# A change to a kernel

A Trainium2 kernel in Tile for eight cores. Each change is traced through the code before it is run; then its result is given, and at the end why.

## The inputs

From the reference program:

~~~python
D_MODEL = 2048
BATCH = 1
SEQ = 256
DEPTH = 2
CHUNK = 64
EPS = 1e-6
D_MIX = D_MODEL
D_LRU = D_MIX // 2
LRU_BLOCKS = 16
LRU_BLOCK = D_LRU // LRU_BLOCKS
CONV_WIDTH = 4
LRU_C = 8.0
HEAD_DIM = 64
N_Q_HEADS = (D_MIX - D_LRU) // HEAD_DIM
N_KV_HEADS = 2
Q_PER_KV = N_Q_HEADS // N_KV_HEADS
Q_DIM = N_Q_HEADS * HEAD_DIM
KV_DIM = N_KV_HEADS * HEAD_DIM
IN_COLS = 2 * D_LRU + Q_DIM + 2 * KV_DIM
WINDOW = 128
WINDOW_CHUNKS = WINDOW // CHUNK
S5_GROUP = 16
S5_GROUPS = D_MODEL // S5_GROUP
S5_STATE = 64
D_FF = 4 * D_MODEL
N_EVEN = (DEPTH + 1) // 2
N_ODD = DEPTH // 2
NEG_INF = -1e30
kernel_name = "hybrid_rglru_swa_sink_s5_trunk"
~~~

The reference program's inputs, by name, type and shape, before any split over the cores:

~~~text
x: bfloat16 [1, 256, 2048]
mix_norm_e: bfloat16 [1, 2048]
w_in_e: bfloat16 [1, 2048, 3328]
conv_w: bfloat16 [1, 4, 1024]
conv_b: bfloat16 [1, 1024]
lru_wa: bfloat16 [1, 16, 64, 64]
lru_ba: bfloat16 [1, 1024]
lru_wx: bfloat16 [1, 16, 64, 64]
lru_bx: bfloat16 [1, 1024]
lru_lambda: bfloat16 [1, 1024]
q_gain: bfloat16 [1, 64]
k_gain: bfloat16 [1, 64]
sinks: bfloat16 [1, 16]
w_out_e: bfloat16 [1, 2048, 2048]
mix_norm_o: bfloat16 [1, 2048]
s5_lam_re: bfloat16 [1, 128, 64]
s5_lam_im: bfloat16 [1, 128, 64]
s5_log_step: bfloat16 [1, 128]
s5_b_re: bfloat16 [1, 128, 64, 16]
s5_b_im: bfloat16 [1, 128, 64, 16]
s5_c_re: bfloat16 [1, 128, 16, 64]
s5_c_im: bfloat16 [1, 128, 16, 64]
s5_d: bfloat16 [1, 2048]
w_glu: bfloat16 [1, 2048, 4096]
ffn_norm: bfloat16 [2, 2048]
w_up: bfloat16 [2, 2048, 8192]
w_down: bfloat16 [2, 8192, 2048]
~~~

## The kernel

This version passes the check below. Parts that the changes do not touch are left out, as marked.

~~~python
import contextlib
import math
from concourse import bass, mybir
ACT = mybir.ActivationFunctionType
ALU = mybir.AluOpType
AX = mybir.AxisListType
F32 = mybir.dt.float32
BF = mybir.dt.bfloat16
FP = mybir.dt.float16
ALL = ("core_a", "core_b", "hbm")
EPS = 1e-6
T = 128
# ... lines 13 to 15 left out
RT2048 = math.sqrt(2048.0)
# ... lines 17 to 40 left out
def kernel(tc, ins, outs):
# ... lines 42 to 45 left out
    with (
# ... lines 47 to 49 left out
        tc.psum_pool(name="mm", bufs=4) as pmm,
        tc.psum_pool(name="sm", bufs=4) as psm,
    ):
# ... lines 53 to 68 stand in the diff
            @staticmethod
            def tile(shape, dt, name, tag):
                size = math.prod(shape[1:]) * (4 if dt == F32 else 2)
                if tag in ("part", "hid", "ht"):
                    return w0.tile(shape, dt, name=name, tag=tag, bufs=2)
                if tag in ("ca", "cb", "da", "db"):
                    return w0.tile(shape, dt, name=name, tag=tag, bufs=1)
                tag, bufs = ("A", 8) if size > 544 else ("H", 7) if size > 64 else ("S", 8)
                return w0.tile(shape, dt, name=name, tag=tag, bufs=bufs)
        def mmt(shape, dt=F32, name="mm"):
            return pmm.tile(shape, dt, name=name, tag="mm")
        def smt(shape, dt=F32, name="sm"):
            return psm.tile(shape, dt, name=name, tag="sm")
        def run(g):
            for _ in g:
                pass
        def weave(main, plan):
            n = 0
            for _ in main:
                n += 1
                for g in plan.get(n, ()):
                    next(g, None)
        ctx.enter_context(tc.manual_schedule())
        recv = {}
        rxg1 = cst([128, 2, 8, 256], FP, "r_xg1")
# ... lines 94 to 105 stand in the diff
            sp.dma_start(out=xt[h][:], in_=ins["x"][0, h * T:(h + 1) * T, :])
        lr = cst([16, 2, 64], BF, "lr")
        li = cst([16, 2, 64], BF, "li")
# ... lines 109 to 119 stand in the diff
        sp.dma_start(out=w_in[:, :, 0:128], in_=wsrc[:, :, bass.ds(pid * 128, 128)])
        sp.dma_start(out=w_in[:, :, 128:256], in_=wsrc[:, :, bass.ds(pid * 128 + 1024, 128)])
        sp.dma_start(out=w_in[:, :, 256:384], in_=wsrc[:, :, bass.ds(pid * 128 + 2048, 128)])
        sp.dma_start(out=w_in[:, :, 384:448], in_=wsrc[:, :, bass.ds(kv * 64 + 3072, 64)])
        sp.dma_start(out=w_in[:, :, 448:512], in_=wsrc[:, :, bass.ds(kv * 64 + 3200, 64)])
        xo = cst([128, 2, 256], BF, "xo")
        sp.dma_start(out=xo[:], in_=ins["x"][0].rearrange("(h t) d -> t h d", h=2)[:, :, bass.ds(pid * 256, 256)])
        w_out = cst([128, 16, 256], BF, "w_out")
        sp.dma_start(out=w_out[:], in_=ins["w_out_e"][0].rearrange("(k p) n -> p k n", p=128))
        paced = []
        def load(out, in_):
            d = sp.dma_start(out=out, in_=in_)
            if len(paced) >= 2:
                tc.add_manual_dep(d.ins, paced[-2].ins.name,
# ... lines 134 to 159 left out
        idf = cst([128, 128], F32, "idf")
# ... lines 161 to 163 left out
        idb = cst([128, 128], BF, "idb")
        pool.tensor_copy(idb[:], idf[:])
        onef = cst([128, 128], F32, "onef")
# ... lines 167 to 170 left out
        bx = cst([128, 16, 16], BF, "bx")
        cl = cst([128, 2, 2, 64], BF, "cl")
        dg = cst([16, 2, 16], BF, "dg")
        pool.dma_start(out=prm[4:8, :], in_=ins["conv_w"][0])
# ... lines 175 to 181 stand in the diff
        pool.dma_start(out=wa[:], in_=ins["lru_wa"][0].rearrange("b i j -> (b i) j"))
        pool.dma_start(out=wx[:], in_=ins["lru_wx"][0].rearrange("b i j -> (b i) j"))
        idh = cst([128, 128], FP, "idh")
# ... lines 185 to 191 left out
        sgn = cst([128, 1], F32, "sgn")
# ... lines 193 to 197 left out
        pool.dma_start(out=cl[:, :, 0, :], in_=ins["s5_c_re"][0].rearrange("(t g) h n -> (g h) t n", t=2))
        pool.dma_start(out=cl[:, :, 1, :], in_=ins["s5_c_im"][0].rearrange("(t g) h n -> (g h) t n", t=2))
        pool.dma_start(out=dg[:, 0, :], in_=ins["s5_d"][0].rearrange("(g p) -> g p", p=16))
# ... lines 201 to 210 stand in the diff
        rs = cst([128, 2], F32, "rs")
# ... lines 212 to 283 stand in the diff
        pool.memset(si[:], 0.0)
# ... lines 285 to 292 stand in the diff
        pool.tensor_tensor(pi[:], mag[:], sn[:, :, 33:42], ALU.mult)
        cf = cst([128, 6, 16], F32, "cf")
        nr, ni, den, t0, cr_, ci_ = (cf[:, i, :] for i in range(6))
        pool.tensor_scalar(nr, pr[:, :, 1], -1.0, None, ALU.add)
        pool.tensor_copy(ni, pi[:, :, 1])
        dve.tensor_tensor(den, LR, LR, ALU.mult)
        dve.tensor_tensor(t0, LI, LI, ALU.mult)
        dve.tensor_tensor(den, den, t0, ALU.add)
        dve.reciprocal(den, den)
        dve.tensor_scalar(den, den, 1.0 / 16, None, ALU.mult)
        pool.tensor_tensor(cr_, nr, LR, ALU.mult)
        pool.tensor_tensor(t0, ni, LI, ALU.mult)
        pool.tensor_tensor(cr_, cr_, t0, ALU.add)
        pool.tensor_tensor(cr_, cr_, den, ALU.mult)
        pool.tensor_tensor(ci_, ni, LR, ALU.mult)
        pool.tensor_tensor(t0, nr, LI, ALU.mult)
        pool.tensor_tensor(ci_, ci_, t0, ALU.subtract)
        pool.tensor_tensor(ci_, ci_, den, ALU.mult)
        er = cst([128, 16, 8], F32, "er")
        ei = cst([128, 16, 8], F32, "ei")
        et = cst([128, 16, 8], F32, "et")
        def bc8(a):
            return a.unsqueeze(2).to_broadcast([128, 16, 8])
        p7, i7 = pr[:, :, 7::-1], pi[:, :, 7::-1]
        pool.tensor_tensor(er[:], p7, bc8(cr_), ALU.mult)
        pool.tensor_tensor(et[:], i7, bc8(ci_), ALU.mult)
        pool.tensor_tensor(er[:], er[:], et[:], ALU.subtract)
        pool.tensor_tensor(ei[:], p7, bc8(ci_), ALU.mult)
        pool.tensor_tensor(et[:], i7, bc8(cr_), ALU.mult)
        pool.tensor_tensor(ei[:], ei[:], et[:], ALU.add)
        nei = cst([128, 16, 8], F32, "nei")
        pool.tensor_scalar(nei[:], ei[:], sgn[:], -1.0, ALU.mult, ALU.mult)
        psw = cst([128, 128], BF, "psw")
        pool.tensor_copy(psw[:, 0:64], idf[:, 64:128])
# ... lines 327 to 334 stand in the diff
                sh = [128, 4, 8, 16]
                eng.tensor_tensor(exa[:], p[:, gs].unsqueeze(3).to_broadcast(sh), x[:, gs].unsqueeze(2).to_broadcast(sh), ALU.mult)
# ... lines 337 to 347 stand in the diff
                    d = d.rearrange("p r f -> p (r f)")
                elif key[0] == "o":
                    d = d.bitcast(BF)
# ... lines 351 to 376 stand in the diff
                    for b in range(2):
                        bs = slice(64 * b, 64 * b + 64)
# ... lines 379 to 484 stand in the diff
                    pe.matmul(pq[h][:], hT[:, k, h * T:h * T + T], w_in[:, k, 256:512], start=k == 0, stop=k == 15)
            pbk = smt([128, 2], F32, "pbk")
            skf = cst([1, 2], F32, "skf")
            dve.tensor_copy(skf[:], sk2[:])
            pe.matmul(pbk[:], onef[0:1, :], skf[:], start=True, stop=True)
            sink = cst([128, 1], F32, "sink")
# ... lines 491 to 493 left out
            by = cst([128, 16, 16], BF, "by")
# ... lines 495 to 516 left out
            Wt = cst([128, 2, 16, 8, 16], FP, "Wt", "hT")
            W = [Wt[:, 0], Wt[:, 1]]
            bq = cst([128, 16, 128], BF, "bq", "xt0")
# ... lines 520 to 526 stand in the diff
                pool.tensor_scalar(npi[:, 1], pr[:, :, 1:9], -1.0, None, ALU.mult)
                sif = w.tile([128, 16], F32, name="sif", tag="S")
                dve.tensor_reduce(sif[:], idf[:].rearrange("p (r c) -> p c r", r=8), axis=AX.X, op=ALU.add)
# ... lines 530 to 543 left out
            def tables_pe():
                for g4 in range(4):
# ... lines 546 to 553 left out
                    for g in range(4):
                        gg = 4 * g4 + g
                        flat = exz[:, gg].rearrange("p s h -> p (s h)")
                        for s in range(8):
                            pe.matmul(ptz[:, g, 16 * s:16 * s + 16], flat[:, (7 - s) * 16:(7 - s) * 16 + 128],
                                      crn[:, gg, :], start=True, stop=True)
                    for g in range(4):
                        gg = 4 * g4 + g
# ... lines 562 to 579 stand in the diff
                xg = w.tile([128, 2, T], FP, name="xg", tag="xg")
                dve.tensor_tensor(xg[:], xT, gff[:, 2 * layer:2 * layer + 2].unsqueeze(2).to_broadcast([128, 2, T]),
                                  ALU.mult)
# ... lines 583 to 598 left out
            def ffn(h, layer, xmt, pattern):
                nm = str(layer)
                up, dn = ups[layer], dns[layer]
                XG = (rxg1[:, h] if layer else recv["xg0", h][:]).rearrange("p r (a t) -> p r a t", a=2)
                hid = w.tile([128, 8, T], FP, name="hid", tag="hid")
# ... lines 604 to 609 stand in the diff
                            pe.matmul(pu[:, m, :], up[mm_ // 2][:, k, (mm_ % 2) * 128:(mm_ % 2) * 128 + 128],
                                      XG[:, k // 2, k % 2, :], start=k == 0, stop=k == 15)
                        if b == 0 and m == 1:
                            prc = smt([128, 1], F32, "prc")
                            pe.matmul(prc[:], recv["ss" + nm, h][:], onef[0:8, 0:1], start=True, stop=True)
# ... lines 615 to 629 stand in the diff
                    pd = mmt([128, 512], F32, "pd")
                    for k in range(8):
                        pe.matmul(pd[:], hid[:, k, :], dn[n][:, k, :], start=k == 0, stop=k == 7)
                    dst, src = part[:, 512 * n:512 * n + 512], pd[:]
                    if layer == 0:
                        dst = dst.rearrange("p (o h g) -> p o g h", o=2, h=16)
                        src = src.rearrange("p (o g h) -> p o g h", o=2, h=16)
# ... lines 637 to 643 left out
                dve.tensor_tensor(own, own, xmt, ALU.add)
                send(("p" + nm, h), part[:], rearrange=pattern, **({"sizes": {"c": 16}} if "c" in pattern else {}))
# ... lines 646 to 666 stand in the diff
            G = [cst([128, 16, 17], F32, f"G{h}") for h in range(2)]
            def s5(h):
                P = recv["p0", h][:]
                Pf = P.rearrange("p s f -> p (s f)")
                pu = smt([128, 16, 16], F32, "pU")
                for g in range(16):
                    pe.matmul(pu[:, g, :], Pf[:, g::16], si[:, 112:128], start=True, stop=True)
                sq = w.tile([128, 16, 16], F32, name="usq", tag="usq")
# ... lines 675 to 750 left out
            def glu_(h):
                Z = recv["z", h][:].rearrange("p r (a t) -> p r a t", a=2)
                pgg = mmt([128, 2, T], F32, "pgg")
                pgv = mmt([128, 2, T], F32, "pgv")
                for dst, off in ((pgg, 256), (pgv, 0)):
                    for i in range(2):
                        for k in range(16):
                            pe.matmul(dst[:, i, :], glu[:, k, off + 128 * i:off + 128 * i + 128],
                                      Z[:, k // 2, k % 2, :], start=k == 0, stop=k == 15)
                        if off == 0 and i == 1:
                            break
                        yield
                    if off:
                        th = w.tile([128, 2, T], F32, name="th", tag="th")
                        act.activation(th[:], pgg[:], ACT.Tanh, scale=8.0)
                dve.scalar_tensor_tensor(th[:], th[:], 1.0, pgv[:], ALU.add, ALU.mult)
                x2 = w.tile([128, 2, T], F32, name="x2", tag="x2")
                dve.scalar_tensor_tensor(x2[:], th[:], 8.0, x1T[h][:], ALU.mult, ALU.add)
                norm_send(1, h, x2[:], xmt1[h][:], "1")
                yield
            def output(h):
# ... lines 772 to 778 left out
                dst = out[0, h * T:(h + 1) * T, :].rearrange("(c s) d -> s c d", s=8)
                for s in range(8):
# ... lines 781 to 789 stand in the diff
                n += 1
                if n <= 8 and n % 2 == 0:
# ... lines 792 to 810 stand in the diff
            weave(f11, {7: [o0]})
            run(o0)
            run(output(1))
~~~

## The check

Each version is built for the chip and then run in the instruction-level simulator with its race detector on. The run must end, and the outputs must be finite and agree with the reference within bounds. A version can fail by a data race, a semaphore race, a deadlock, NaN or inf, wrong values, a read of memory that it has not written, or a refusal by the build. The simulator fills memory that was never written with NaN and refuses most reads of bytes that still belong to an earlier tile. Tile gives a tile its slot at its first write; tiles of one tag take their slots in the order in which the code first writes them, while other ready work may be reordered; a deadlock over slots is found when the kernel is built.

## Change 1, to the kernel above

~~~diff
--- before.py
+++ after.py
@@ -53,16 +53,21 @@
         def cst(shape, dt, name, tag=None):
             return c.tile(shape, dt, name=name, tag=tag or name)
         I32 = mybir.dt.int32
-        def rsqrt(dst, x):
-            sh = list(x.shape)
-            n = math.prod(sh[1:])
-            t = wtile(sh, F32, "nt")
+        def rsqrt_steps(dst, x):
+            t = wtile(list(x.shape), F32, "nt")
             dve.tensor_scalar(dst.bitcast(I32), x.bitcast(I32), 1, -1, ALU.logical_shift_right, ALU.bitwise_xor)
+            yield
             dve.tensor_scalar(dst.bitcast(I32), dst.bitcast(I32), float(0x5f3759e0), None, ALU.add)
+            yield
             for _ in range(2):
                 dve.tensor_tensor(t[:], dst, dst, ALU.mult)
+                yield
                 dve.scalar_tensor_tensor(t[:], t[:], -0.5, x, ALU.mult, ALU.mult)
+                yield
                 dve.scalar_tensor_tensor(dst, t[:], 1.5, dst, ALU.add, ALU.mult)
+                yield
+        def rsqrt(dst, x):
+            run(rsqrt_steps(dst, x))
         def wtile(sh, dt, name):
             return w.tile(sh, dt, name=name, tag=name)
         class w:
@@ -94,12 +99,15 @@
         for h in range(2):
             ra = cst([128, 8, 256], FP, f"r_a{h}")
             rb_ = cst([128, 8, 256], FP, f"r_b{h}")
-            recv["mix", h] = recv["p0", h] = recv["p1", h] = ra
+            recv["p0", h] = recv["p1", h] = ra
             recv["xg0", h] = recv["z", h] = recv["o", h] = rb_
             recv["ss0", h] = cst([8, T], F32, f"r_ss0{h}")
             recv["su", h] = cst([128, 8, 16], F32, f"r_su{h}")
             recv["xg1", h] = rxg1[:, h]
             recv["ss1", h] = cst([8, T], F32, f"r_ss1{h}")
+        recv["lru", 0] = recv["p0", 0]
+        for h in range(2):
+            recv["att", h] = recv["p0", 1][:].rearrange("p r f -> p (r f)")[:, 1024 * h:1024 * h + 1024].rearrange("p (r t) -> p r t", r=8)
         sem_of = {k: i for i, k in enumerate(recv)}
         xt = [cst([128, 2048], BF, f"xt{h}") for h in range(2)]
         for h in range(2):
@@ -109,11 +117,13 @@
         lst = cst([16, 1], BF, "lst")
         pra = cst([16, 128], BF, "pra")
         prm = cst([16, 128], BF, "prm")
+        lmr = cst([1, 128], BF, "lmr")
         dve.memset(prm[:], 0.0)
         act.dma_start(out=lst[:], in_=ins["s5_log_step"][0, :, None])
         act.dma_start(out=pra[:], in_=ins["mix_norm_e"][0].rearrange("(k p) -> k p", p=128))
         act.dma_start(out=li[:, 0, :], in_=ins["s5_lam_im"][0])
         act.dma_start(out=lr[:, 0, :], in_=ins["s5_lam_re"][0])
+        act.dma_start(out=lmr[:], in_=ins["lru_lambda"][:, :])
         w_in = cst([128, 16, 512], BF, "w_in")
         wsrc = ins["w_in_e"][0].rearrange("(k p) n -> p k n", p=128)
         kv = pid // 4
@@ -175,7 +185,6 @@
         pool.dma_start(out=prm[8:9, :], in_=ins["conv_b"][:, :])
         pool.dma_start(out=prm[9:10, :], in_=ins["lru_ba"][:, :])
         pool.dma_start(out=prm[10:11, :], in_=ins["lru_bx"][:, :])
-        pool.dma_start(out=prm[11:12, :], in_=ins["lru_lambda"][:, :])
         pool.dma_start(out=prm[0:4, :], in_=ins["ffn_norm"].rearrange("l (i p) -> (l i) p", p=128))
         pool.dma_start(out=prm[12:13, 0:64], in_=ins["q_gain"][:, :])
         pool.dma_start(out=prm[13:14, 0:64], in_=ins["k_gain"][:, :])
@@ -201,10 +210,22 @@
         pool.dma_start(out=dg[:, 1, :], in_=ins["mix_norm_o"][0].rearrange("(g p) -> g p", p=16))
         stp = cst([16, 1], F32, "stp")
         act.activation(stp[:], lst[:], ACT.Exp)
+        spr4 = w.tile([1, 4, 128], F32, name="spr4", tag="part")
+        dve.scalar_tensor_tensor(spr4[:, 0, :], lmr[:], -1.0, lmr[:], ALU.mult, ALU.max)
+        act.activation(spr4[:, 1, :], spr4[:, 0, :], ACT.Exp, scale=-1.0)
+        act.activation(spr4[:, 2, :], spr4[:, 1, :], ACT.Ln, bias=1.0)
+        dve.tensor_scalar(spr4[:, 3, :], lmr[:], -1.0, 0.0, ALU.mult, ALU.max)
         pga = smt([128, 16], BF, "pga")
         pe.transpose(pga[:], pra[:], idb[0:16, 0:16])
         gm = cst([128, 16], F32, "gm")
         dve.tensor_copy(gm[:], pga[:])
+        dve.tensor_copy(lr[:, 1, :], lr[:, 0, :])
+        dve.tensor_copy(li[:, 1, :], li[:, 0, :])
+        aa = w.tile([16, 2, 128], F32, name="aa", tag="A")
+        lrf = w.tile([16, 2, 128], F32, name="lrf", tag="A")
+        for i, t in enumerate((lr, li)):
+            dve.tensor_scalar(aa[:, i, :], t[:].rearrange("g d n -> g (d n)"), stp[:], None, ALU.mult)
+            dve.tensor_copy(lrf[:, i, :], t[:].rearrange("g d n -> g (d n)"))
         hT = cst([128, 16, 256], FP, "hT")
         ss = cst([128, 2], F32, "ss")
         rs0 = cst([128, 2], F32, "rs0")
@@ -212,72 +233,80 @@
         junk = w.tile([128, 2048], BF, name="junk", tag="part")
         for h in range(2):
             act.activation(junk[:], xt[h][:], ACT.Square, accum_out=ss[:, h:h + 1])
+        for h in range(2):
             for q in range(4):
                 pt = smt([128, 4, T], BF, "pt")
                 for k in range(4):
                     kk = 4 * q + k
                     pe.transpose(pt[:, k, :], xt[h][:, kk * 128:kk * 128 + 128], idb[:])
-                dve.tensor_tensor(hT[:, 4 * q:4 * q + 4, h * T:h * T + T], pt[:],
-                                  gm[:, 4 * q:4 * q + 4].unsqueeze(2).to_broadcast([128, 4, T]), ALU.mult)
-        dve.tensor_copy(lr[:, 1, :], lr[:, 0, :])
-        dve.tensor_copy(li[:, 1, :], li[:, 0, :])
-        aa = w.tile([16, 2, 128], F32, name="aa", tag="A")
-        lrf = w.tile([16, 2, 128], F32, name="lrf", tag="A")
-        for i, t in enumerate((lr, li)):
-            dve.tensor_scalar(aa[:, i, :], t[:].rearrange("g d n -> g (d n)"), stp[:], None, ALU.mult)
-            dve.tensor_copy(lrf[:, i, :], t[:].rearrange("g d n -> g (d n)"))
+                if h == 1 and q % 2:
+                    for k in range(4):
+                        kk = 4 * q + k
+                        act.activation(hT[:, kk, h * T:h * T + T], pt[:, k, :], ACT.Copy, scale=gm[:, kk:kk + 1])
+                else:
+                    dve.tensor_tensor(hT[:, 4 * q:4 * q + 4, h * T:h * T + T], pt[:],
+                                      gm[:, 4 * q:4 * q + 4].unsqueeze(2).to_broadcast([128, 4, T]), ALU.mult)
+        px = mmt([128, 256], F32, "px")
+        pg = mmt([128, 256], F32, "pg")
+        pq = [mmt([128, 256], F32, "pq") for h in range(2)]
         pst = smt([128, 4, 16], F32, "pst")
         for i in range(2):
             pe.transpose(pst[:, i, :], aa[:, i, :], idf[0:16, 0:16])
             pe.transpose(pst[:, 2 + i, :], lrf[:, i, :], idf[0:16, 0:16])
+        pps = smt([128, 16], BF, "pps")
+        pe.transpose(pps[:], prm[:], idb[0:16, 0:16])
+        plm = smt([128, 1], F32, "plm")
+        pe.matmul(plm[:], spr4[:, 2, :], onef[0:1, 0:1], start=True, stop=False)
+        pe.matmul(plm[:], spr4[:, 3, :], onef[0:1, 0:1], start=False, stop=True)
+        for k in range(16):
+            pe.matmul(px[:], w_in[:, k, 0:128], hT[:, k, :], start=k == 0, stop=k == 15)
         st4 = cst([128, 4, 16], F32, "st4")
         dve.tensor_copy(st4[:], pst[:])
         AR, TH, LR, LI = (st4[:, i, :] for i in range(4))
-        dve.tensor_scalar(rs0[:], ss[:], 1.0 / 2048, EPS, ALU.mult, ALU.add)
-        rsqrt(rs[:], rs0[:])
-        prs = smt([128, 2, T], F32, "prs")
-        for h in range(2):
-            pe.matmul(prs[:, h, :], rs[:, h:h + 1].to_broadcast([128, 128]), idf[:], start=True, stop=True)
         mag = cst([128, 16, 9], F32, "mag")
         pool.tensor_tensor(mag[:], AR.unsqueeze(2).to_broadcast([128, 16, 9]),
                            iot[:, 0:9].unsqueeze(1).to_broadcast([128, 16, 9]), ALU.mult)
-        act.activation(mag[:], mag[:], ACT.Exp)
         NA = 42
         ang = w.tile([128, 16, NA], F32, name="ang", tag="part")
         tmp = w.tile([128, 16, NA], F32, name="angt", tag="part")
         thb = TH.unsqueeze(2)
+        rq = rsqrt_steps(rs[:], rs0[:])
+        dve.tensor_scalar(rs0[:], ss[:], 1.0 / 2048, EPS, ALU.mult, ALU.add)
         dve.tensor_tensor(ang[:, :, 0:33], thb.to_broadcast([128, 16, 33]),
                           r8c[:].unsqueeze(1).to_broadcast([128, 16, 33]), ALU.mult)
+        next(rq)
         dve.tensor_tensor(ang[:, :, 33:42], thb.to_broadcast([128, 16, 9]),
                           iot[:, 0:9].unsqueeze(1).to_broadcast([128, 16, 9]), ALU.mult)
+        next(rq)
         dve.tensor_scalar(tmp[:], ang[:], 1.0 / (2 * math.pi), MAGIC, ALU.mult, ALU.add)
+        next(rq)
         dve.tensor_scalar(tmp[:], tmp[:], MAGIC, None, ALU.subtract)
+        next(rq)
         dve.scalar_tensor_tensor(ang[:], tmp[:], -PI2_HI, ang[:], ALU.mult, ALU.add)
+        next(rq)
         dve.scalar_tensor_tensor(ang[:], tmp[:], -PI2_LO, ang[:], ALU.mult, ALU.add)
+        next(rq)
         dve.tensor_scalar(ang[:], ang[:], 3.1415925, -3.1415925, ALU.min, ALU.max)
-        rsb = cst([128, 256], F32, "rsb")
-        dve.tensor_copy(rsb[:], prs[:].rearrange("p h t -> p (h t)"))
-        pps = smt([128, 16], BF, "pps")
-        pe.transpose(pps[:], prm[:], idb[0:16, 0:16])
-        pc = cst([128, 16], F32, "pc")
-        dve.tensor_copy(pc[:], pps[:])
-        lam = pc[:, 11:12]
-        sp1 = cst([128, 4], F32, "sp1")
-        dve.scalar_tensor_tensor(sp1[:, 1:2], lam, -1.0, lam, ALU.mult, ALU.max)
-        act.activation(sp1[:, 2:3], sp1[:, 1:2], ACT.Exp, scale=-1.0)
-        act.activation(sp1[:, 3:4], sp1[:, 2:3], ACT.Ln, bias=1.0)
+        run(rq)
+        prs = smt([128, 2, T], F32, "prs")
+        for h in range(2):
+            pe.matmul(prs[:, h, :], rs[:, h:h + 1].to_broadcast([128, 128]), idf[:], start=True, stop=True)
         sn = cst([128, 16, NA], F32, "sn")
         cs = cst([128, 16, NA], F32, "cs")
         act.activation(sn[:], ang[:], ACT.Sin)
         act.activation(tmp[:], ang[:], ACT.Sin, scale=0.5)
-        dve.tensor_scalar(sp1[:, 0:1], lam, -1.0, 0.0, ALU.mult, ALU.max)
+        act.activation(cs[:], tmp[:], ACT.Square)
+        pc = cst([128, 16], F32, "pc")
+        dve.tensor_copy(pc[:], pps[:])
         c8 = cst([128, 2], F32, "c8")
-        dve.tensor_scalar(c8[:, 0:1], sp1[:, 0:1], sp1[:, 3:4], 4.0, ALU.add, ALU.mult)
-        dve.tensor_scalar(c8[:, 1:2], c8[:, 0:1], -1.0, None, ALU.mult)
+        dve.tensor_scalar(c8[:, 0:1], plm[:], 4.0, None, ALU.mult)
+        dve.tensor_scalar(c8[:, 1:2], plm[:], -4.0, None, ALU.mult)
         hba = cst([128, 2], F32, "hba")
         dve.tensor_scalar(hba[:], pc[:, 9:11], 0.5, None, ALU.mult)
         gff = cst([128, 4], F32, "gff")
         dve.tensor_scalar(gff[:], pc[:, 0:4], 1.0 / 16, None, ALU.mult)
+        rsb = cst([128, 256], F32, "rsb")
+        dve.tensor_copy(rsb[:], prs[:].rearrange("p h t -> p (h t)"))
         gqk = cst([64, 1], F32, "gqk")
         dve.tensor_scalar(gqk[:], pc[0:64, 12:13], pc[0:64, 13:14], 8.0, ALU.mult, ALU.mult)
         si = cst([128, 240], FP, "si")
@@ -285,8 +314,7 @@
         sel = cst([128, 2, 2, 16], FP, "sel")
         idv = idf[:].rearrange("p (i j x) -> p j i x", i=2, j=2)
         pool.tensor_scalar(sel[:], idv[:, :, :, 0:16], 1.0 / 16, None, ALU.mult)
-        pool.tensor_tensor(tmp[:], tmp[:], tmp[:], ALU.mult)
-        pool.tensor_scalar(cs[:], tmp[:], -2.0, 1.0, ALU.mult, ALU.add)
+        pool.tensor_scalar(cs[:], cs[:], -2.0, 1.0, ALU.mult, ALU.add)
         pr = cst([128, 16, 9], F32, "pr")
         pi = cst([128, 16, 9], F32, "pi")
         pool.tensor_tensor(pr[:], mag[:], cs[:, :, 33:42], ALU.mult)
@@ -327,8 +355,8 @@
         pool.tensor_copy(psw[:, 64:128], idf[:, 0:64])
         exz = rxg1[:].rearrange("p h r f -> p (h r f)").bitcast(BF)[:, 0:3840].rearrange("p (g s h) -> p g s h", g=16, s=15)
         pool.memset(exz[:, :, 8:15, :], 0.0)
-        def combine(eng, tags, dst, p, x, q, y):
-            for hf in range(4):
+        def combine(eng, tags, dst, p, x, q, y, parts):
+            for hf in parts:
                 gs = slice(4 * hf, 4 * hf + 4)
                 exa = w.tile([128, 4, 8, 16], F32, name="exa", tag=tags[0])
                 exb = w.tile([128, 4, 8, 16], F32, name="exb", tag=tags[1])
@@ -337,11 +365,11 @@
                 eng.tensor_tensor(exb[:], q[:, gs].unsqueeze(3).to_broadcast(sh), y[:, gs].unsqueeze(2).to_broadcast(sh), ALU.mult)
                 eng.tensor_tensor(dst[:, gs], exa[:], exb[:], ALU.add)
                 yield
-        with tc.collective(replica_groups=[list(range(8))], shared_outs=[rxg1[:]] + [r[:] for r in {id(r): r for k, r in recv.items() if k[0] != "xg1"}.values()],
+        with tc.collective(replica_groups=[list(range(8))], shared_outs=[rxg1[:]] + [r[:] for r in {id(r): r for k, r in recv.items() if k[0] not in ("xg1", "att")}.values()],
                            sems=len(recv)) as cc:
             def send(key, src, **pattern):
                 dst = recv[key]
-                dst = dst if key[0] == "xg1" else dst[:]
+                dst = dst if key[0] in ("xg1", "att") else dst[:]
                 sem = cc.sems[sem_of[key]]
                 d = dst
                 if key[0] == "p0":
@@ -351,26 +379,22 @@
                 inc = cc.remote_dma_broadcast_einops(d, src, remote_sem=sem, **pattern)
                 cc.wait_inc(sem, inc, acquire=[dst])
             GATHER = {"repeat": "R p f -> S p R f"}
-            px = mmt([128, 256], F32, "px")
-            pg = mmt([128, 256], F32, "pg")
-            pq = [mmt([128, 256], F32, "pq") for h in range(2)]
-            for dst, cs_ in ((px, 0), (pg, 128)):
-                for k in range(16):
-                    pe.matmul(dst[:], w_in[:, k, cs_:cs_ + 128], hT[:, k, :], start=k == 0, stop=k == 15)
-            mixed = [cst([128, 2, T], FP, f"mixed{h}") for h in range(2)]
+            for k in range(16):
+                pe.matmul(pg[:], w_in[:, k, 128:256], hT[:, k, :], start=k == 0, stop=k == 15)
+            mlru = cst([128, 256], FP, "mlru")
+            dummy = cst([1, 4], F32, "dummy")
+            dve.memset(dummy[:], 1.0)
             def lru():
                 f32t = lambda name: w.tile([128, 256], F32, name=name, tag="A")
                 xb = w.tile([128, 259], F32, name="xb", tag="A")
                 dve.memset(xb[:, 0:3], 0.0)
                 dve.tensor_tensor(xb[:, 3:259], px[:], rsb[:], ALU.mult)
-                gt = f32t("gt")
-                dve.tensor_tensor(gt[:], pg[:], rsb[:], ALU.mult)
                 xc = f32t("xc")
                 dve.tensor_scalar(xc[:], xb[:, 0:256], pc[:, 4:5], pc[:, 8:9], ALU.mult, ALU.add)
                 for k in range(1, 4):
                     dve.scalar_tensor_tensor(xc[:], xb[:, k:k + 256], pc[:, 4 + k:5 + k], xc[:],
                                              ALU.mult, ALU.add)
-                xch = cst([128, 256], FP, "xch")
+                xch = w.tile([128, 256], FP, name="xch", tag="H")
                 act.copy(xch[:], xc[:])
                 pgt = smt([128, 2, 256], F32, "pgt")
                 for i, wt in enumerate((wa, wx)):
@@ -379,106 +403,113 @@
                         pe.matmul(pgt[bs, i, :], wt[bs, :], xch[bs, :], start=True, stop=True)
                 thr, thi = f32t("thr"), f32t("thi")
                 act.activation(thr[:], pgt[:, 0, :], ACT.Tanh, bias=hba[:, 0:1], scale=0.5)
-                act.activation(thi[:], pgt[:, 1, :], ACT.Tanh, bias=hba[:, 1:2], scale=0.5)
                 a = f32t("la")
                 act.activation(a[:], thr[:], ACT.Exp, bias=c8[:, 1:2], scale=c8[:, 1:2])
+                act.activation(thi[:], pgt[:, 1, :], ACT.Tanh, bias=hba[:, 1:2], scale=0.5)
+                gt = f32t("gt")
+                dve.tensor_tensor(gt[:], pg[:], rsb[:], ALU.mult)
                 nl = f32t("nl")
                 dve.tensor_scalar(nl[:], thr[:], c8[:, 0:1], c8[:, 0:1], ALU.mult, ALU.add)
                 act.activation(nl[:], nl[:], ACT.Tanh)
                 a2 = f32t("a2")
                 act.activation(a2[:], a[:], ACT.Square)
-                dve.scalar_tensor_tensor(a2[:], a2[:], 1.0, nl[:], ALU.add, ALU.mult)
-                dve.tensor_scalar(a2[:], a2[:], 0.25, 1e-20, ALU.mult, ALU.max)
-                act.activation(a2[:], a2[:], ACT.Ln)
-                act.activation(a2[:], a2[:], ACT.Exp, scale=0.5)
-                u = f32t("lu")
-                dve.scalar_tensor_tensor(u[:], thi[:], 1.0, xc[:], ALU.add, ALU.mult)
-                dve.tensor_tensor(u[:], u[:], a2[:], ALU.mult)
-                hh = f32t("hh")
-                dve.tensor_tensor_scan(hh[:], a[:], u[:], 0.0, ALU.mult, ALU.add)
                 g2 = f32t("g2")
                 act.activation(g2[:], gt[:], ACT.Square)
+                dve.scalar_tensor_tensor(a2[:], a2[:], 1.0, nl[:], ALU.add, ALU.mult)
                 dve.tensor_scalar(g2[:], g2[:], 0.044715, 1.0, ALU.mult, ALU.add)
                 dve.tensor_tensor(g2[:], g2[:], gt[:], ALU.mult)
                 act.activation(g2[:], g2[:], ACT.Tanh, scale=math.sqrt(2.0 / math.pi))
+                act.activation(mag[:], mag[:], ACT.Exp)
+                act.activation(dummy[:, 0:1], dummy[:, 1:2], ACT.Sqrt)
+                act.activation(a2[:], a2[:], ACT.Sqrt, scale=0.25)
+                act.activation(dummy[:, 0:1], dummy[:, 1:2], ACT.Exp)
+                u = thi
+                dve.scalar_tensor_tensor(u[:], thi[:], 1.0, xc[:], ALU.add, ALU.mult)
                 dve.scalar_tensor_tensor(g2[:], g2[:], 1.0, gt[:], ALU.add, ALU.mult)
-                for h in range(2):
-                    hs = slice(h * T, h * T + T)
-                    dve.scalar_tensor_tensor(mixed[h][:, 0, :], hh[:, hs], 0.5, g2[:, hs], ALU.mult, ALU.mult)
+                dve.tensor_tensor(u[:], u[:], a2[:], ALU.mult)
+                dve.tensor_tensor_scan(nl[:], a[:], u[:], 0.0, ALU.mult, ALU.add)
+                dve.scalar_tensor_tensor(mlru[:], nl[:], 0.5, g2[:], ALU.mult, ALU.mult)
+                send(("lru", 0), mlru[:], **GATHER)
             kT = cst([64, 256], FP, "kT")
             vt = [cst([128, 64], FP, f"vt{h}") for h in range(2)]
             v2 = cst([128, 64], FP, "v2")
-            def attention(h):
-                sq = w.tile([128, 192], F32, name="asq", tag="asq")
-                act.activation(sq[:], pq[h][:, 0:192], ACT.Square, scale=rs[:, h:h + 1])
-                s3 = w.tile([128, 3], F32, name="s3", tag="s3")
-                dve.tensor_reduce(s3[:], sq[:].rearrange("p (a d) -> p a d", a=3), axis=AX.X, op=ALU.add)
-                dve.tensor_scalar(s3[:], s3[:], 64 * EPS, None, ALU.add)
-                yield
-                s3q = w.tile([128, 3], F32, name="s3q", tag="s3q")
-                rsqrt(s3q[:], s3[:])
-                dve.tensor_scalar(s3[:], s3q[:], rs[:, h:h + 1], None, ALU.mult)
-                yield
-                qk = w.tile([128, 3, 64], FP, name="qk", tag="qk")
-                dve.tensor_tensor(qk[:], pq[h][:, 0:192].rearrange("p (a d) -> p a d", a=3),
-                                  s3[:].unsqueeze(2).to_broadcast([128, 3, 64]), ALU.mult)
-                act.activation(vt[h][:], pq[h][:, 192:256], ACT.Copy, scale=rs[:, h:h + 1])
-                if h == 1:
-                    act.copy(v2[0:64], vt[1][0:64])
-                    act.copy(v2[64:128], vt[0][64:128])
-                yield
-                ptq = smt([64, 3, T], FP, "ptq")
-                for a in range(3):
-                    pe.transpose(ptq[:, a, :], qk[:, a, :], idh[:])
-                qT = w.tile([64, 2, 2, 64], FP, name="qT", tag="qT")
-                act.copy(qT[:].rearrange("d j e q -> d e j q"), ptq[:, 0:2, :].rearrange("d e (j q) -> d e j q", j=2))
-                dve.tensor_scalar(kT[:, h * T:h * T + T], ptq[:, 2, :], gqk[:], None, ALU.mult)
-                yield
-                psc = smt([128, 2, 128], F32, "psc")
-                for j in range(2):
-                    n = 2 * h + j
-                    lhs = qT[:, j].rearrange("d e q -> d (e q)")
-                    if j == 1:
-                        pe.matmul(psc[:, 1, :], lhs, kT[:, 64 * (n - 1):64 * (n + 1)], start=True, stop=True)
+            matt = cst([128, 2, T], FP, "matt")
+            def att_norm():
+                s6 = w.tile([128, 2, 3], F32, name="s6", tag="S")
+                s6q = w.tile([128, 2, 3], F32, name="s6q", tag="S")
+                for h in range(2):
+                    sq = w.tile([128, 192], F32, name="asq", tag="A")
+                    act.activation(sq[:], pq[h][:, 0:192], ACT.Square, scale=rs[:, h:h + 1])
+                    dve.tensor_reduce(s6[:, h, :], sq[:].rearrange("p (a d) -> p a d", a=3), axis=AX.X, op=ALU.add)
+                dve.tensor_scalar(s6[:], s6[:], 64 * EPS, None, ALU.add)
+                rsqrt(s6q[:], s6[:])
+                dve.tensor_tensor(s6[:], s6q[:], rs[:].unsqueeze(2).to_broadcast([128, 2, 3]), ALU.mult)
+                qk = []
+                for h in range(2):
+                    t = w.tile([128, 3, 64], FP, name="qk", tag="H")
+                    dve.tensor_tensor(t[:], pq[h][:, 0:192].rearrange("p (a d) -> p a d", a=3),
+                                      s6[:, h, :].unsqueeze(2).to_broadcast([128, 3, 64]), ALU.mult)
+                    act.activation(vt[h][:], pq[h][:, 192:256], ACT.Copy, scale=rs[:, h:h + 1])
+                    qk.append(t)
+                act.copy(v2[0:64], vt[1][0:64])
+                act.copy(v2[64:128], vt[0][64:128])
+                qT = []
+                for h in range(2):
+                    ptq = smt([64, 3, T], FP, "ptq")
+                    for a in range(3):
+                        pe.transpose(ptq[:, a, :], qk[h][:, a, :], idh[:])
+                    t = w.tile([64, 2, 2, 64], FP, name="qT", tag="H")
+                    act.copy(t[:].rearrange("d j e q -> d e j q"), ptq[:, 0:2, :].rearrange("d e (j q) -> d e j q", j=2))
+                    dve.tensor_scalar(kT[:, h * T:h * T + T], ptq[:, 2, :], gqk[:], None, ALU.mult)
+                    qT.append(t)
+                return qT
+            def att_scores(qT):
+                psc = smt([128, 4, 128], F32, "psc")
+                for n in range(4):
+                    lhs = qT[n // 2][:, n % 2].rearrange("d e q -> d (e q)")
+                    if n % 2:
+                        pe.matmul(psc[:, n, :], lhs, kT[:, 64 * (n - 1):64 * (n + 1)], start=True, stop=True)
                     else:
                         prev = n - 1 if n else 0
-                        pe.matmul(psc[:, 0, 0:64], lhs, kT[:, 64 * n:64 * n + 64], start=True, stop=True)
-                        pe.matmul(psc[:, 0, 64:128], lhs, kT[:, 64 * prev:64 * prev + 64], start=True, stop=True)
-                yield
-                m = w.tile([128, 6], F32, name="am", tag="am")
-                dve.tensor_reduce(m[:, 0:2], psc[:], axis=AX.X, op=ALU.max)
-                dve.tensor_scalar(m[:, 0:2], m[:, 0:2], sink[:], -1.0, ALU.max, ALU.mult)
-                yield
-                p = w.tile([128, 2, 128], F32, name="ap", tag="ap")
-                for j in range(2):
-                    nk = 64 if (h == 0 and j == 0) else 128
-                    act.activation(p[:, j, 0:nk], psc[:, j, 0:nk], ACT.Exp, bias=m[:, j:j + 1],
-                                   accum_out=m[:, 2 + j:3 + j])
-                    if nk == 64:
-                        dve.memset(p[:, 0, 64:128], 0.0)
-                yield
-                dve.tensor_scalar(m[:, 4:6], m[:, 0:2], sink[:], None, ALU.add)
-                act.activation(m[:, 4:6], m[:, 4:6], ACT.Exp)
-                dve.tensor_tensor(m[:, 2:4], m[:, 2:4], m[:, 4:6], ALU.add)
-                dve.reciprocal(m[:, 2:4], m[:, 2:4])
-                yield
-                pn = w.tile([128, 2, 128], FP, name="pn", tag="pn")
-                dve.tensor_tensor(pn[:], p[:], m[:, 2:4].unsqueeze(2).to_broadcast([128, 2, 128]), ALU.mult)
-                yield
-                ppt = smt([128, 2, 128], FP, "ppt")
-                for j in range(2):
-                    pe.transpose(ppt[:, j, :], pn[:, j, :], idh[:])
-                pT = w.tile([128, 2, 128], FP, name="pT", tag="pT")
-                dve.tensor_copy(pT[:], ppt[:])
-                yield
-                pot = smt([128, T], F32, "pot")
-                for j in range(2):
-                    v = vt[h] if j == 1 or h == 0 else v2
-                    for e in range(2):
-                        pe.matmul(pot[64 * e:64 * e + 64, 64 * j:64 * j + 64], v[:],
-                                  pT[:, j, 64 * e:64 * e + 64], start=True, stop=True)
-                act.copy(mixed[h][:, 1, :], pot[:])
-                send(("mix", h), mixed[h][:].rearrange("p a t -> p (a t)"), **GATHER)
+                        pe.matmul(psc[:, n, 0:64], lhs, kT[:, 64 * n:64 * n + 64], start=True, stop=True)
+                        pe.matmul(psc[:, n, 64:128], lhs, kT[:, 64 * prev:64 * prev + 64], start=True, stop=True)
+                return psc
+            def att_softmax(psc):
+                m = w.tile([128, 12], F32, name="am", tag="S")
+                dve.tensor_reduce(m[:, 0:4], psc[:], axis=AX.X, op=ALU.max)
+                dve.tensor_scalar(m[:, 0:4], m[:, 0:4], sink[:], -1.0, ALU.max, ALU.mult)
+                dve.tensor_scalar(m[:, 8:12], m[:, 0:4], sink[:], None, ALU.add)
+                p = w0.tile([128, 4, 128], F32, name="ap", tag="ht", bufs=2)
+                dve.memset(p[:, 0, 64:128], 0.0)
+                act.activation(m[:, 8:12], m[:, 8:12], ACT.Exp)
+                for n in range(4):
+                    nk = 64 if n == 0 else 128
+                    act.activation(p[:, n, 0:nk], psc[:, n, 0:nk], ACT.Exp, bias=m[:, n:n + 1],
+                                   accum_out=m[:, 4 + n:5 + n])
+                act.activation(dummy[:, 0:1], dummy[:, 1:2], ACT.Gelu_apprx_tanh)
+                dve.tensor_tensor(m[:, 4:8], m[:, 4:8], m[:, 8:12], ALU.add)
+                dve.reciprocal(m[:, 4:8], m[:, 4:8])
+                pn = w0.tile([128, 4, 128], FP, name="pn", tag="hid", bufs=2)
+                dve.tensor_tensor(pn[:], p[:], m[:, 4:8].unsqueeze(2).to_broadcast([128, 4, 128]), ALU.mult)
+                return pn
+            def att_out(pn):
+                for h in range(2):
+                    ppt = smt([128, 2, 128], FP, "ppt")
+                    for j in range(2):
+                        pe.transpose(ppt[:, j, :], pn[:, 2 * h + j, :], idh[:])
+                    pT = w.tile([128, 2, 128], FP, name="pT", tag="H")
+                    if h:
+                        act.copy(pT[:], ppt[:])
+                    else:
+                        dve.tensor_copy(pT[:], ppt[:])
+                    pot = smt([128, T], F32, "pot")
+                    for j in range(2):
+                        v = vt[h] if j == 1 or h == 0 else v2
+                        for e in range(2):
+                            pe.matmul(pot[64 * e:64 * e + 64, 64 * j:64 * j + 64], v[:],
+                                      pT[:, j, 64 * e:64 * e + 64], start=True, stop=True)
+                    dve.tensor_copy(matt[:, h, :], pot[:])
+                    send(("att", h), matt[:, h, :], **GATHER)
             lru()
             for h in range(2):
                 for k in range(16):
@@ -520,7 +551,6 @@
             bj = cst([128, 16, 128], BF, "bj", "xt1")
             tz = cst([128, 16, 128], FP, "tz")
             def tables_late():
-                pool.tensor_scalar(crn[:], CX, sgn[:], None, ALU.mult)
                 pool.tensor_scalar(spr[:, 0], pr[:, :, 1:9], sgn[:], None, ALU.mult)
                 pool.tensor_scalar(spr[:, 1], pi[:, :, 1:9], sgn[:], -1.0, ALU.mult, ALU.mult)
                 pool.tensor_scalar(npi[:, 0], pi[:, :, 1:9], -1.0, None, ALU.mult)
@@ -562,18 +592,29 @@
                         dve.scalar_tensor_tensor(tz[:, gg, :], idf[:], dgT[:, 0, gg:gg + 1], ptz[:, g, :],
                                                  ALU.mult, ALU.add)
                     yield
-            ex = combine(pool, ("ca", "cb"), exz[:, :, 0:8, :], er[:], bx[:], nei[:], by[:])
-            w1 = combine(pool, ("ca", "cb"), W[1], spr[:, 1], CX, npi[:, 1], CY)
-            w0_ = combine(dve, ("da", "db"), W[0], spr[:, 0], CX, npi[:, 0], CY)
-            at = [attention(0), attention(1)]
-            live = list(at)
-            while live:
-                for g in list(live):
-                    if next(g, 1) == 1:
-                        live.remove(g)
+            exa_ = combine(pool, ("ca", "cb"), exz[:, :, 0:8, :], er[:], bx[:], nei[:], by[:], (0, 1, 2))
+            exb_ = combine(dve, ("da", "db"), exz[:, :, 0:8, :], er[:], bx[:], nei[:], by[:], (3,))
+            w1 = combine(pool, ("ca", "cb"), W[1], spr[:, 1], CX, npi[:, 1], CY, range(4))
+            w0_ = combine(dve, ("da", "db"), W[0], spr[:, 0], CX, npi[:, 0], CY, range(4))
+            tp = tables_pe()
             bc_operands()
+            pool.tensor_scalar(crn[:], CX, sgn[:], None, ALU.mult)
+            next(exa_)
+            psc = att_scores(att_norm())
+            pn = att_softmax(psc)
+            pxm = [mmt([128, 2, T], F32, "pxm") for h in range(2)]
+            L = recv["lru", 0]
+            for h in range(2):
+                for i in range(2):
+                    for k in range(8):
+                        pe.matmul(pxm[h][:, i, :], w_out[:, k, 128 * i:128 * i + 128], L[:, k, h * T:h * T + T],
+                                  start=k == 0 and i == 0, stop=False, skip_group_check=True)
+                    pe.matmul(pxm[h][:, i, :], xo[:, h, 128 * i:128 * i + 128], idb[:], start=False, stop=False,
+                              skip_group_check=True)
+            att_out(pn)
+            run(exa_)
             tables_late()
-            next(ex)
+            run(exb_)
             def norm_send(layer, h, xT, xmt, nm):
                 sq = w.tile([128, 2, T], BF, name="nsq", tag="nsq")
                 act.activation(sq[:], xT, ACT.Square)
@@ -604,6 +645,8 @@
                 rb = w.tile([128, T], F32, name="rb", tag="A")
                 for b in range(2):
                     pu = mmt([128, 4, T], F32, "pu")
+                    if b == 0:
+                        pu0 = pu
                     for m in range(4):
                         mm_ = 4 * b + m
                         for k in range(16):
@@ -615,15 +658,17 @@
                             rc = w.tile([128, 2], F32, name="rc", tag="rc")
                             dve.tensor_scalar(rc[:, 0:1], prc[:], 2048 * EPS, None, ALU.add)
                             rsqrt(rc[:, 1:2], rc[:, 0:1])
-                        if b == 0 and m == 2:
+                        if b == 1 and m == 0:
                             prb = smt([128, T], F32, "prb")
                             pe.matmul(prb[:], rc[:, 1:2].to_broadcast([128, 128]), idf[:], start=True, stop=True)
                             act.copy(rb[:], prb[:])
-                        if m == 3:
+                        if (b, m) in ((1, 0), (1, 3)):
                             t = w.tile([128, 4, T], F32, name="ht", tag="ht")
-                            dve.scalar_tensor_tensor(t[:], pu[:], 0.0, rb[:].unsqueeze(1).to_broadcast([128, 4, T]),
+                            src = pu0 if m == 0 else pu
+                            bb = 0 if m == 0 else 1
+                            dve.scalar_tensor_tensor(t[:], src[:], 0.0, rb[:].unsqueeze(1).to_broadcast([128, 4, T]),
                                                      ALU.max, ALU.mult)
-                            act.activation(hid[:, 4 * b:4 * b + 4, :], t[:], ACT.Square, scale=RT2048 * 2.0)
+                            act.activation(hid[:, 4 * bb:4 * bb + 4, :], t[:], ACT.Square, scale=RT2048 * 2.0)
                         yield
                 part = w.tile([128, 2048], FP, name="part", tag="part")
                 for n in range(4):
@@ -646,21 +691,20 @@
                 yield
             xmt0 = [cst([128, 256], FP, f"xmt0{h}") for h in range(2)]
             def stage3(h):
-                M = recv["mix", h][:].rearrange("p r (a t) -> p r a t", a=2)
-                pxm = mmt([128, 2, T], F32, "pxm")
+                M = recv["att", h]
                 for i in range(2):
-                    for k in range(16):
-                        pe.matmul(pxm[:, i, :], w_out[:, k, 128 * i:128 * i + 128], M[:, k % 8, k // 8, :],
-                                  start=k == 0, stop=False)
-                    pe.matmul(pxm[:, i, :], xo[:, h, 128 * i:128 * i + 128], idb[:], start=False, stop=True)
-                norm_send(0, h, pxm[:], xmt0[h][:], "0")
+                    for k in range(8):
+                        pe.matmul(pxm[h][:, i, :], w_out[:, 8 + k, 128 * i:128 * i + 128], M[:, k, :],
+                                  start=False, stop=k == 7 and i == 1, skip_group_check=True)
+                norm_send(0, h, pxm[h][:], xmt0[h][:], "0")
+            next(tp)
             stage3(0)
             stage3(1)
-            run(ex)
+            run(tp)
             P0 = "R (c s) (S f) -> S (R c) (s f)"
             P1 = "R p (S f) -> S p R f"
             f00, f01 = ffn(0, 0, xmt0[0][:], P0), ffn(1, 0, xmt0[1][:], P0)
-            weave(f00, {1: [w1], 2: [w0_, w1], 3: [w1], 4: [w0_], 6: [w0_], 7: [w1], 8: [w0_], 9: [w1, w0_]})
+            weave(f00, {1: [w1], 2: [w0_, w1], 3: [w1], 4: [w0_], 6: [w0_], 7: [w1], 8: [w0_]})
             run(w1)
             run(w0_)
             x1T = [cst([128, 2, T], F32, f"x1T{h}") for h in range(2)]
@@ -781,9 +825,8 @@
                     eng = sp if s % 2 or h == 0 else act
                     eng.dma_start(out=dst[s], in_=recv["o", h][16 * s:16 * s + 16].rearrange("p r f -> p (r f)").bitcast(BF))
                 yield
-            tp = tables_pe()
-            run(tp)
             s0, s1 = s5(0), s5(1)
+            g0, g1 = glu_(0), glu_(1)
             ups[1], dns[1] = [], []
             n = 0
             for _ in f01:
@@ -792,19 +835,18 @@
                     ups[1].append(load_up(1, n // 2 - 1))
                 if n > 8:
                     dns[1].append(load_dn(1, n - 9))
-                if n in (3, 4, 6, 8, 9, 10):
+                if n in (2, 3, 5, 6, 8, 9):
                     next(s0, None)
-            run(s0)
-            g0, g1 = glu_(0), glu_(1)
-            weave(g0, {3: [s1], 4: [s1]})
-            next(s1)
+                if n == 11:
+                    run(s0)
+                    run(g0)
             f10, f11 = ffn(0, 1, xmt1[0][:], P1), ffn(1, 1, xmt1[1][:], P1)
             n = 0
             for _ in f10:
                 n += 1
-                if n in (1, 3, 5):
+                if n in (2, 3, 5, 6, 8, 9):
                     next(s1, None)
-                if n == 8:
+                if n == 11:
                     run(s1)
                     run(g1)
             o0 = output(0)
~~~

### Trace

1. Hunks, in order.
 - `rsqrt` becomes the generator `rsqrt_steps`; its scratch `nt` is in tag S.
 - `recv`: "mix" goes. "lru" is the tile of `p0,0`; `att,h` are two 1024-column views of `p0,1`. The semaphore count changes.
 - `lmr` is loaded on the ACT queue, and row 11 of `prm` is no longer loaded.
 - `spr4` (tag "part") holds the softplus parts. The `lr`/`li`/`aa`/`lrf` block moves up.
 - Some `hT` scaling moves to ACT. `px`, `pg`, `pq` move up. `plm` is new in "sm". The `Exp` on `mag` leaves this place. `rsqrt` is interleaved with the angle work. `cs` is squared on ACT.
 - `combine` takes `parts`; `shared_outs` drops "att".
 - `lru()`: `mlru`, `dummy`, `Sqrt` in place of Ln/Exp, and the `Exp` on `mag` now sits here.
 - Attention is split into four functions over both halves.
 - `crn` moves; `pxm` is accumulated in two portions.
 - `ffn` keeps `pu0` until b=1.
 - `tp`, `s0`, `g0`, `s1` are placed elsewhere.

2. `rsqrt_steps`. The yields number 2 + 3·2 = 8. Six `next(rq)` calls and then `run(rq)` finish it. The generator is made before `rs0` is written; is `rs0` read too soon? The body starts only at the first `next(rq)`, after `dve.tensor_scalar(rs0[:], ss[:], ...)`. Then `prs` reads `rs` after `run(rq)`. Closed.

3. Receive buffers. `ra` is 8·256 = 2048 columns; `att,0` is 0:1024 and `att,1` is 1024:2048, each [128, 8, 128], matching `matt[:, h, :]` under GATHER. Keys were 20, and are now 18 + 1 + 2 = 21; `sems=len(recv)` follows.
 Can a peer's `p0,1` land on `att` still being read? A peer sends `p0,1` at the end of its `ffn(1, 0)`, which needs `xg0,1` from every core. Each core sends that after its `stage3(1)` matmuls, whose PE work follows `stage3(0)`. So every read of both views comes first.
 For `p0,0` over "lru": the peer needs `xg0,0`, sent after `stage3(0)`, and the reads of `L` for both h are earlier on PE. The Trainium skill's TensorE page states that MATMULs start and complete in program order. Closed.

4. Tag "part", two slots: `spr4`, `junk`, then `ang` and `tmp`. By the first write of `tmp` both slots must have come free, so the two `plm` matmuls must be done. Before these on PE stand the `pt`, `pst` and `pps` transposes, fed by DVE and ACT work issued earlier than `ang`. No cycle.

5. Tag "sm", four slots: around `prs` the live tiles are `pst`, `pps`, `plm`, `prs`. `prs` takes a free slot; the last `pt` is read by ACT copies (h=1, q=3) that stand before. `pgt` then takes another free one; that of `pst` is freed by the `st4` copy. Closed.

6. `plm`: 128 rows, K=1. Softplus(−λ) = ln(1+exp(−|λ|)) + max(−λ, 0) is the sum of the two accumulated matmuls, the first with `start=True`. `c8` becomes 4 and −4 times that, as before. Row 11 of `prm` is still zeroed by `dve.memset(prm[:], 0.0)`, so `pps` reads nothing unwritten.

7. `mag`. The old code had the pool product AR·k, then `act.activation(mag[:], mag[:], ACT.Exp)`, then further down `pool.tensor_tensor(pr[:], mag[:], cs[:, :, 33:42], ALU.mult)` and the `pi` product. Now the only printed `Exp` on `mag` is inside `lru()`, after the Tanh on `g2`. Where is `lru()` called? Within `with tc.collective(...)`, after the definitions of `combine` and of `lru` itself. The `pr` and `pi` lines stand outside and above that block.
 Does something make `pr` wait for the later `Exp`? Dependencies come from access history in the order the code emits. `pr` is emitted before the `Exp`, so `pr` depends on the pool product alone, and the in-place `Exp` becomes a later writer that waits for `pr` and `pi` to have read. Ordered, so no race, but ordered the wrong way.
 By hand: for k=0, `mag` = AR·0 = 0, so `pr[:, :, 0]` = 0, where exp(0)·cos(0) = 1 is due. For k=1, `pr` = AR·cos(TH) in place of exp(AR)·cos(TH). For k=8 it is 8·AR·cos(8·TH).

8. Reach of that. `nr` = pr[1] − 1, then `cr_`, `ci_`, then `er`, `ei` from `pr[:, :, 7::-1]`. `er` feeds `exz`, and `spr`, `npi` in `tables_late` take `pr[:, :, 1:9]` and `pi[:, :, 1:9]`, which feed `W`. The printed code does not recompute `pr` or `pi` after the `Exp`; both are pool results taken before the collective block. So the state-space layer gets wrong powers and input factors. All are products of bounded numbers with no new division, so they stay finite. The layer feeds the GLU, `x2` and the output.

9. Can the moved `Exp` deadlock? ACT waits for pool's `pr` and `pi`. These need `cs` and `sn`, whose ACT parts (Sin, Sin, Square) precede `lru()`. No pool instruction up to there waits on `lru()`. No cycle.

10. Rest of `lru()`. Tag A, eight slots: aa 0, lrf 1, xb 2, xc 3, thr 4, la 5, thi 6, gt 7, nl 0, a2 1, g2 2. `g2` takes the slot of `xb`, last read by the convolution, which is earlier. `Sqrt` input: `a2` = (1+a²)·tanh(c8(thr+1)) ≥ 0, so no NaN. `dummy` is filled by memset before use.

11. PSUM in `pxm`: `start` holds only at k=0, i=0. The Trainium skill's PSUM page says this clears the bits of the whole bank, so the first i=1 write overwrites and later ones add; `stage3` goes on with `start=False`. Tag "mm": px, pg, pq, pq, then `pxm` twice on the slots of px and pg, freed by DVE in `lru()`. `psc` is 4·128·4 = 2048 bytes, one bank. Which pool `ptz` uses is left out; each is consumed by its own loop trip.

12. `combine`: `exa_` covers 0, 1, 2 and `exb_` covers 3; both finish before `next(tp)`. `crn` is written after `bc_operands()` and before `tp`. In `ffn`, `rb` is first written at (1, 0), before both uses. `run(s0)`, `run(g0)` at n=11 of `f01` follow the send of `p0,0` at the end of `f00`, so `xg1,0` exists before `f10`.

13. Weighing: deadlock, race and unwritten-read questions closed in steps 3 to 6 and 9 to 12, as far as the lines are printed. Step 7 is certain on every schedule: `pr` and `pi` use the exponent instead of its exponential. The forecast is a complete run with finite, wrong outputs.

Verdict before the run: it gives wrong values (chance of passing: 4 in 100).

### Result

The version produced NaN or inf.

~~~text
concourse.bass_interp.WorkerFailure: Worker process crashed during simulation: 1 (exit code 1), 2 (exit code 1), 3 (exit code 1), 4 (exit code 1), 5 (exit code 1), 6 (exit code 1), 7 (exit code 1), 8 (exit code 1)
Worker 1 raised bass_rust.NonfiniteError: the PE array's copy of I-1559's weights has 3 nonfinite elements, 0.03662109375%
(The other workers' errors are in this exception's `raised`, and on stderr.)
~~~

## Trying a fix

Step 7 found this fault: `pr` and `pi` take `mag` before its `Exp`. The 3 nonfinite elements in the weights of I-1559 are likely an overflow downstream, in left-out state-space code. The repair must restore `Exp` ahead of `pr`; moving one line suffices.

~~~diff
--- before.py
+++ after.py
@@ -267,4 +267,5 @@
         pool.tensor_tensor(mag[:], AR.unsqueeze(2).to_broadcast([128, 16, 9]),
                            iot[:, 0:9].unsqueeze(1).to_broadcast([128, 16, 9]), ALU.mult)
+        act.activation(mag[:], mag[:], ACT.Exp)
         NA = 42
         ang = w.tile([128, 16, NA], F32, name="ang", tag="part")
@@ -420,5 +421,4 @@
                 dve.tensor_tensor(g2[:], g2[:], gt[:], ALU.mult)
                 act.activation(g2[:], g2[:], ACT.Tanh, scale=math.sqrt(2.0 / math.pi))
-                act.activation(mag[:], mag[:], ACT.Exp)
                 act.activation(dummy[:, 0:1], dummy[:, 1:2], ACT.Sqrt)
                 act.activation(a2[:], a2[:], ACT.Sqrt, scale=0.25)
~~~

`Exp` now reads the Pool product and precedes both readers, so `pr` and `pi` get true decay magnitudes. It waits only for `st4`, whose PE and DVE sources stand earlier, so no cycle or new tile arises. The main risk is that the nonfinite weights come from another, left-out line, since the printed arithmetic alone does not show the overflow. Chance of passing: 77 in 100.

The patched version passed the check.

The check passes, so moving one line cured the fault, and the nonfinite values went with it. Their route stays the try's guess at left-out code; the patched version was not run on a chip. "It waits only for `st4`" is false: the Pool product also reads `iot[:, 0:9]`. The patch gives up only the place of this `Exp` inside `lru()`. No other printed place needs mending.

## Why change 1 failed

The rule comes from the code: program order decides which value of `mag` a reader gets. Before the change, the `Exp` stood between the Pool product and both readers.

What step 8 missed is the size of the wrong factors. With k=1, `nr` is AR·cos(TH) − 1, near −1 when AR is small, so `cr_` and `ci_` grow roughly by 1/|λ·step|. In `er` and `ei` the wrong powers, which carry a factor AR, take most of that back. The wrong powers also feed `W`, and AR·k has no bound where exp(AR·k) with negative AR stays at or below 1; `tz` and `Wt` are FP16. The run with only the `Exp` moved back shows that the nonfinite values came from this order, but not which tile held them first.

On a chip the harm is real: the same instructions in the same dependency order multiply by the exponent, so the results are wrong whether or not anything checks for nonfinite weights.

The trace in hindsight. Step 7 found the real cause. Step 8 went wrong: "All are products of bounded numbers with no new division, so they stay finite." No bound was computed, and AR·k, unlike exp(AR·k) with negative AR, grows with |AR|. The division was already there, `dve.reciprocal(den, den)`; what changed is its numerator, where the −1 in `pool.tensor_scalar(nr, pr[:, :, 1], -1.0, None, ALU.add)` no longer cancels against exp(AR)·cos(TH). That leaves, apart from the 1/16, about −1/λ in place of about the step in `cr_` and `ci_`.

`er` and `ei` multiply this by AR·k again, so it does not by itself show an overflow. The destinations `tz` and `Wt`, printed as FP, have a small range, so overflow had to be weighed before writing "finite". Step 13 repeated the claim. The size of λ and of the step is not printed, so overflow could be suspected from these lines but not proved. The recounts of steps 3, 5 and 10 (21 keys, slots of tags sm and A) hold.

To carry over. When an in-place transform of a buffer is moved later, list every reader between its old and new place. Before calling the wrong result finite, follow it through each reciprocal whose numerator relied on cancellation and into each FP16 tile.
